# A change to a kernel

A Trainium2 kernel in raw Bass. Each change is traced through the code before it is run; then its result is given, and at the end why.

## The inputs

From the reference program:

~~~python
D_MODEL = 2048
BATCH = 1
SEQ = 256
DEPTH = 1
HEAD_DIM = 64
N_HEADS_SWA = 16
N_KV_SWA = 2
N_HEADS_FOX = 16
WINDOW = 128
BLOCK = 128
D_FF = 5632
CONV_WIDTH = 3
EPS = 1e-6
D_SWA = N_HEADS_SWA * HEAD_DIM
D_KV_SWA = N_KV_SWA * HEAD_DIM
D_FOX = N_HEADS_FOX * HEAD_DIM
D_MIX = D_SWA + D_FOX
D_IN = D_SWA + 2 * D_KV_SWA + 3 * D_FOX + N_HEADS_FOX
CTX_LEN = 256
GRID_W = 64
N_Q_HEADS = D_MODEL // (2 * HEAD_DIM)
N_KV_HEADS = N_Q_HEADS // 4
ATTN_WIDTH = N_Q_HEADS * HEAD_DIM
KV_WIDTH = N_KV_HEADS * HEAD_DIM
POOL_WINDOWS = (2, 4, 8, 16)
POOL_GROUPS = len(POOL_WINDOWS)
POOL_WIDTH = D_MODEL - ATTN_WIDTH
POOL_GROUP_DIM = POOL_WIDTH // POOL_GROUPS
MIX_WIDTH = ATTN_WIDTH + POOL_WIDTH
IN_WIDTH = ATTN_WIDTH + 2 * KV_WIDTH + POOL_WIDTH
D_FF_2 = 4 * D_MODEL
ROPE_BASE = 10000.0
N_MOD = 6
NEG_INF = -1e30
_drawn_inputs = setup_inputs
def setup_inputs(seed=0):
    out = dict(first_inputs(seed))
    for name, value in second_inputs(seed + 1).items():
        if name != "x":
            out[name + "_2"] = value
    return out
def setup_inputs(seed=0):
    import zlib
    import numpy as np
    out = dict(_drawn_inputs(seed))
    spreads = {}
    factors = {'conv_b': 3.515,
     'ctx_2': 6.005,
     'norm_attn_w_2': 8.0,
     'norm_mlp_w_2': 8.0,
     'b_ada_2': 2.928,
     'attn_sink_2': 8.0,
     'pool_scale_2': 4.858,
     'final_norm_w_2': 2.91}
    for name, (base, spread) in spreads.items():
        noise = np.random.default_rng([zlib.crc32(name.encode()), seed]).standard_normal(out[name].shape)
        drawn = base * np.exp(spread * noise) if base else spread * noise
        out[name] = __import__('jax').numpy.asarray(drawn.astype(out[name].dtype))
    for name, factor in factors.items():
        out[name] = (out[name] * factor).astype(out[name].dtype)
    return out
~~~

## The kernel

This version passes the check below. Parts that the changes do not touch are left out, as marked.

~~~python
from contextlib import ExitStack
import numpy as np
import concourse.bass as bass
from concourse import mybir
F32 = mybir.dt.float32
F32R = mybir.dt.float32r
ALU = mybir.AluOpType
ACT = mybir.ActivationFunctionType
AX_X = mybir.AxisListType.X
P = 128
TOK = 256
NB = TOK // P
D = 2048
# ... lines 14 to 16 left out
EPS = 1e-6
N = 512
CK = N // P
LOADK = 4
STEPK = 2
# ... lines 22 to 29 left out
W_IN2 = 2560
# ... lines 31 to 33 left out
GROUPS2 = 4
# ... lines 35 to 45 left out
PV = DH + 1
# ... lines 47 to 49 left out
FIRST_LOAD, FIRST_EVAC = {}, {}
_l = _e = 0
for _name, _n, _per in PHASES:
    FIRST_LOAD[_name], FIRST_EVAC[_name] = _l, _e
    _l += _n * _per
# ... lines 55 to 60 stand in the diff
    p = np.arange(P)[:, None]
    c = np.arange(TOK)[None, :]
# ... lines 63 to 84 left out
        lo, hi = np.clip(q - w // 2, 0, TOK), np.clip(q - w // 2 + w, 0, TOK)
        pool[:, g, :] = ((s >= lo) & (s < hi)) / (hi - lo).astype(np.float32) - (s == q)
    return t, np.ascontiguousarray(pool.reshape(NB, P, len(WINDOWS) * TOK).transpose(1, 0, 2))
def build(nc, a):
    ctx = ExitStack()
    base = (nc.sbuf_base + 63) // 64 * 64
    top = [base]
    at = {}
    def region(name, size):
        at[name] = top[0]
        top[0] += size
    KB_ = 1024
# ... lines 97 to 107 left out
    def place(name, shape, where, off=0, dt=F32):
        return nc.alloc_sbuf_tensor_at(name, shape, dt, offset=at[where] + off)
# ... lines 110 to 117 left out
    raw = place("raw", [P, 8, STEPK, N], "raw")
    w_hi = place("w_hi", [P, 4, STEPK, N], "whi", dt=F32R)
    w_lo = place("w_lo", [P, 4, STEPK, N], "wlo", dt=F32R)
    h_hi = place("h_hi", [P, KT, TOK], "h", dt=F32R)
    h_lo = place("h_lo", [P, KT, TOK], "h", 16 * KB_, F32R)
# ... lines 123 to 132 left out
    u_buf = place("u_buf", [P, NB, N], "tmp")
    conv = place("conv", [P, CK, TOK], "tmp", 4 * KB_)
# ... lines 135 to 157 left out
    pt2 = place("pt2", [P, 4, N], "tmp")
    tab2 = place("tab2", [P, C_END - C_MASK], "tmp", 8 * KB_)
# ... lines 160 to 165 stand in the diff
    junk = place("junk", [P, N], "tmp", 8 * KB_)
    stage = place("stage", [P, 7, P], "y", 4 * KB_)
    consts = small("consts", [P, P + 8])
    ident, qscale = consts[:, 0:P], consts[:, P:P + 8]
# ... lines 170 to 175 left out
    adac = small("adac", [P, 8, KT])
    silu = small("silu", [P, 2, KT])
    comb = small("comb", [P, KT])
# ... lines 179 to 181 left out
    ssq = small("ssq", [P, 8])
    xx = small("xx", [P, NB])
    dots = small("dots", [P, 2, NB, 4])
    sums = small("sums", [P, 4])
    unused = small("unused", [P, 1])
    rstd = small("rstd", [P, 4])
    rstdx = small("rstdx", [P, NB])
    rstdc = small("rstdc", [P, NB])
    sq = small("sq", [P, NB, 4])
# ... lines 191 to 203 left out
    G = ctx.enter_context(nc.psum_tensor("G", [P, 4, N], F32))
# ... lines 205 to 211 left out
    hi_ready, lo_ready, step_done = sem("hi_ready"), sem("lo_ready"), sem("step_done")
    bank_evac = sem("bank_evac")
    turned, up_read = sem("turned"), sem("up_read")
# ... lines 215 to 221 left out
    squared, mean_ready, root_ready, rstd_ready = sem("squared"), sem("mean_ready"), sem("root_ready"), sem("rstd_ready")
    xn_act, xn_dve, prep_turned, tmp_act, tmp_dve, prep_hi, h_ready = (
        sem("xn_act"), sem("xn_dve"), sem("prep_turned"), sem("tmp_act"), sem("tmp_dve"), sem("prep_hi"), sem("h_ready"))
    x_new, crossed, block_done = sem("x_new"), sem("crossed"), sem("block_done")
    vchain = sem("vchain")
    row_full, x_again, ctx_in, tab1_in, tab2_in, pool_in, final_in = (
        sem("row_full"), sem("x_again"), sem("ctx_in"), sem("tab1_in"), sem("tab2_in"), sem("pool_in"), sem("final_in"))
# ... lines 229 to 238 left out
    g_turned, g_copied, g_stored = sem("g_turned"), sem("g_copied"), sem("g_stored")
# ... lines 240 to 248 left out
    w_ada = tiles(a["w_ada_2"][0])
    def tokens(t):
# ... lines 251 to 267 stand in the diff
        return src.rearrange("p (g d) -> p g d", d=DH).unsqueeze(2).broadcast_to([P, n, 2, DH])
# ... lines 269 to 275 left out
    NARROW = 7
# ... lines 277 to 436 left out
    def _(act):
# ... lines 438 to 440 left out
        def square(src, total, out=junk):
            if taken[0]:
                act.wait_ge(squared, taken[0])
            act.activation(out[:], src, ACT.Square, accum_out=total).then_inc(squared, 1)
            taken[0] += 1
# ... lines 446 to 454 stand in the diff
            def scale(q):
                cols = slice(q * UCOLS, q * UCOLS + UCOLS)
                act.activation(dst[:, 0, cols], src[:, 0, cols], ACT.Copy, scale=r(q)).then_inc(xn_act, 1)
            return scale
        def high(name, q, gain, hi, k0=0):
# ... lines 460 to 468 left out
        def high_shifted(name, q, gain, shift, hi):
            act.wait_ge(prep_turned, PREP[name] + q + 1)
            if q >= 2:
                act.wait_ge(h_ready, PREP[name] + q - 1)
            for j in range(2):
                k = 2 * q + j
                ins = act.activation(split_tmp(q)[:, TOK * j:TOK * j + TOK], bank(q)[:, TOK * j:TOK * j + TOK], ACT.Identity,
                                     scale=gain[:, k:k + 1], bias=shift[:, k:k + 1])
# ... lines 477 to 487 stand in the diff
                if s + k < STEPS:
                    hi(s + k, d)
        def body(s, d=0, post=None, n=8):
            his(s + 3, 3, d)
            if post:
                post[0]()
            his(s + 6, 1, d)
            if post:
                post[1]()
            his(s + 7, n - 4, d)
        def evac(dst, parity, func=ACT.Copy, width=N, s=None, d=0, scaled=False):
# ... lines 499 to 505 left out
        s0 = 2 * FIRST_LOAD["in1"]
# ... lines 507 to 534 left out
        s0 = 2 * FIRST_LOAD["in1"]
# ... lines 536 to 608 left out
        s0 = 2 * FIRST_LOAD["out1"]
        scale = scale_rows(o1, o1, lambda q: rstd[:, q // 4 * NB:q // 4 * NB + 1])
# ... lines 611 to 647 left out
        def begin(s, high, scale=lambda q: None):
# ... lines 649 to 687 left out
        def y_squares(c):
            act.wait_ge(bank_evac, FIRST_EVAC["down1c"] + 2 * c + 2)
            squares(c, lambda b: y[:, b, c * N:c * N + N])
            act.wait_ge(crossed, c + 1)
            squares(c, lambda b: y[:, b, c * N:c * N + N], sums=dots[:, 0])
        def ctx_squares(g):
            squares(g, lambda b: cx[:, b, g * N:g * N + N], sums=sqc)
        ctx_scale = scale_rows(cx, cx, lambda q: rstdc[:, 0:1])
        def down_body(s, c):
# ... lines 697 to 729 stand in the diff
            if g == "a":
# ... lines 731 to 748 left out
            for c in range(1, 4):
                if n == 6:
# ... lines 751 to 772 stand in the diff
            dst = q2t[:, 4 * g:4 * g + 2, :] if g < 2 else k2t[:, 2 * (g - 2), :].rearrange("p (a n) -> p a n", a=2)
            act.activation(dst, tt((7 + g) % 2)[:, 0:2, :], ACT.Copy).then_inc(qk_act, 1)
# ... lines 775 to 825 left out
        s0 = 2 * FIRST_LOAD["out2"]
        for q in range(4):
            high("out2", q, None, h_hi)
        for q in range(4, UNITS):
            hi(s0 + q - 1)
            high("out2", q, gains[:, POOL_S:], h_hi, 8)
# ... lines 832 to 847 stand in the diff
                act.wait_ge(turned, u + 1 + du)
                act.wait_ge(a_ready, u + du)
                act.activation(conv[:], tt(0), ACT.Square).then_inc(up_read, 1)
            return square, lambda: None
        def group2(s, u, d, du, begun=False, last=False):
            for c in range(4):
                if c == 0 and begun:
                    his(s + 8, 3)
                else:
                    body(s + 8 * c, d, post2(u + c - 1, du) if c else None)
                up_evac(c, s + 8 * c + 8, d, ACT.Relu)
            for c in range(4):
                body(s + 32 + 8 * c, d, None if c else post2(u + 3, du))
                if last and c:
                    new_squares("final")(c - 1)
        group2(s0, u0, 0, 0, begun=True)
        with act.Fori(0, GROUPS2 - 2) as g:
# ... lines 865 to 875 stand in the diff
    @block.vector
    def _(dve):
        chain = [0]
        def link(ins):
            chain[0] += 1
            ins.then_inc(vchain, 1)
            dve.wait_ge(vchain, chain[0])
        def lo(s, d=0, width=N):
# ... lines 884 to 891 stand in the diff
        def ada_op(run, k, d=0, dt=0):
# ... lines 893 to 913 left out
        def ada_finish(q):
            dve.wait_ge(ada_summed, q + 2)
            part, bufs = ADA_ORDER[q]
            dve.tensor_tensor(adac[:, part, :], T[:, 3, 0:KT], bada[:, KT * part:KT * part + KT], ALU.add)
            if len(bufs) == 2:
# ... lines 919 to 934 stand in the diff
                cols = slice(q * UCOLS, q * UCOLS + UCOLS)
                for b in blocks:
                    ins = dve.tensor_scalar(dst[:, b, cols], src[:, b, cols], r(q, b), None, ALU.mult)
                ins.then_inc(xn_dve, 1)
            return scale
        def low(name, q, gain, hi, lo_out, k0=0):
            dve.wait_ge(prep_hi, PREP[name] + q + 1)
            if gain is None:
                ins = dve.tensor_tensor(pair_of(lo_out, q), bank(q), pair_of(hi, q).bitcast(F32), ALU.subtract)
            else:
                for j in range(2):
                    k = 2 * q + j
                    ins = dve.scalar_tensor_tensor(out=lo_out[:, k, :], in0=bank(q)[:, TOK * j:TOK * j + TOK],
# ... lines 948 to 953 stand in the diff
        dve.memset(ones_col[:], 1.0)
        dve.wait_ge(pre_turned, 1)
        dve.tensor_copy(premix[:], G[:, 3, 0:KT]).then_inc(pre_ready, 1)
        dve.wait_ge(pre_ready, 1)
        s0 = 2 * FIRST_LOAD["in1"]
# ... lines 959 to 1104 left out
        scale = scale_rows(o1, o1, lambda q, b: rstd[:, q // 4 * NB + b:q // 4 * NB + b + 1])
# ... lines 1106 to 1110 left out
        s0 = 2 * FIRST_LOAD["out1"]
# ... lines 1112 to 1124 left out
        def weighed(c, b):
            dve.tensor_tensor(y[:, b, c * N:c * N + N], G[:, 2 * (c % 2) + b, :], row[:, c * N:c * N + N],
                              ALU.mult).then_inc(bank_evac, 1)
# ... lines 1128 to 1145 left out
        def residual(q, z=None):
            cols = slice(q * UCOLS, q * UCOLS + UCOLS)
            for b in range(NB):
                src = y[:, b, cols] if z is None else z(b)
                ins = dve.scalar_tensor_tensor(out=x[:, b, cols], in0=src, scalar=rstd[:, b:b + 1], in1=x[:, b, cols],
                                               op0=ALU.mult, op1=ALU.add)
            ins.then_inc(x_new, 1)
# ... lines 1153 to 1176 left out
        def body(s, d=0, post=None, n=8, adas=(), k0=0):
            adas = list(adas)
            for k in range(k0, n):
                lo(s + 3 + k, d)
                if post and k == 2:
                    post[0]()
                elif post and k == 3:
                    post[1]()
                elif not post or k >= 4:
                    left = n - k if not post else n - max(k, 4)
                    for _ in range(-(-len(adas) // left)):
                        ada_op(*adas.pop(0))
# ... lines 1189 to 1211 left out
        def down_evac(c, e, d=0):
            dve.wait_ge(step_done, e + d)
            for b in range(NB):
                dve.tensor_tensor(y[:, b, c * N:c * N + N], y[:, b, c * N:c * N + N], G[:, 2 * (c % 2) + b, :],
                                  ALU.add).then_inc(bank_evac, 1)
# ... lines 1217 to 1231 stand in the diff
            if c == 1:
                los(s + 3, 3)
# ... lines 1234 to 1238 left out
            elif c == 2:
                los(s + 3, 3)
# ... lines 1241 to 1256 stand in the diff
            link(dve.tensor_tensor(dst[:], dst[:], gains[:, norm:norm + KT], ALU.mult))
        tile = 0
        for g, n, run_up, run_down, fin_up, fin_down in (("a", 8, 4, 5, None, 1), ("b", 8, 7, 8, 2, 3),
# ... lines 1260 to 1280 left out
            for c in range(4):
# ... lines 1282 to 1286 left out
                if n == 8 or c < 3:
# ... lines 1288 to 1322 stand in the diff
            cols = slice(DH * first, DH * (first + heads))
# ... lines 1324 to 1326 left out
            for s in range(2):
                ins = dve.tensor_tensor(rot5[:, :, :, s, :], qk5[:, :, :, 1 - s, :],
# ... lines 1329 to 1337 left out
        s0 = 2 * FIRST_LOAD["in2"]
# ... lines 1339 to 1381 left out
        s0 = 2 * FIRST_LOAD["out2"]
# ... lines 1383 to 1387 left out
        for c in range(4):
            if c == 0:
# ... lines 1390 to 1396 stand in the diff
                for b in range(NB):
# ... lines 1398 to 1416 stand in the diff
                dve.tensor_copy(a_hi[:, 4 * c:4 * c + 4, :], conv[:]).then_inc(a_first, 1)
                dve.wait_ge(a_first, u + 1 + du)
                dve.tensor_tensor(a_lo[:, 4 * c:4 * c + 4, :], conv[:], a_hi[:, 4 * c:4 * c + 4, :].bitcast(F32),
                                  ALU.subtract).then_inc(a_ready, 1)
            return lambda: None, split
        def group2(s, u, d, du, first=0, dk=0, dt=0, begun=False, last=False):
# ... lines 1423 to 1427 left out
            for c in range(4):
# ... lines 1429 to 1434 left out
                elif c < 3:
                    down_evac(c, s + 32 + 8 * c + 8, d)
                    dve.wait_ge(bank_evac, FIRST_EVAC["mlp2"] + 16 * GROUPS2 - 8 + 2 * c + 2)
                    gated(c)
# ... lines 1439 to 1454 stand in the diff
            ins = dve.tensor_tensor(x[:, :, cols], x[:, :, cols], y[:, :, cols], ALU.add)
            if c < 3:
                ins.then_inc(x_new, 1)
# ... lines 1458 to 1460 left out
        def weighed_out(cols, blocks):
            n = blocks.stop - blocks.start
            if cols.start == 0:
                dve.wait_ge(final_in, 16)
            dve.tensor_tensor(y[:, blocks, cols], x[:, blocks, cols],
                              final_row[:, cols].unsqueeze(1).broadcast_to([P, n, N]), ALU.mult)
        def g_row(half):
            dve.wait_ge(row_full, 64)
            dve.wait_ge(row_summed, half + 1)
            for c in (2 * half, 2 * half + 1):
                ins = dve.tensor_tensor(row[:, c * N:c * N + N], row[:, c * N:c * N + N], T[:, 2 + c % 2, :], ALU.add)
            ins.then_inc(row_added, 1)
            dve.wait_ge(row_added, half + 1)
        s0, u0 = 2 * FIRST_LOAD["mlp2"], UP0["mlp2"]
        dve.wait_ge(y_zero, 2)
        group2(s0, u0, 0, 0, begun=True)
# ... lines 1477 to 1484 stand in the diff
    @block.tensor
    def _(pe):
        def step(s, parity, acts, kt, first, last, ready=None, d=0, width=N):
            pe.wait_ge(hi_ready, s + 1 + d)
# ... lines 1489 to 1496 stand in the diff
                        ah, al = hi[:, kt + j, b * P:b * P + P], lo[:, kt + j, b * P:b * P + P]
# ... lines 1498 to 1502 left out
        def steps(s, k0, k1, parity, acts, ready, e=None, d=0, de=0, per=8, width=N):
            if k0 == 0 and e is not None and not (isinstance(e, int) and e <= 0):
                pe.wait_ge(bank_evac, e + de)
            for k in range(k0, k1):
                step(s + k, parity, acts, STEPK * k, k == 0, k == per - 1, ready(k), d, width)
        def prepped(name):
            return lambda k: (h_ready, PREP[name] + k + 1)
        H, A = [(h_hi, h_lo)], [(a_hi, a_lo)]
# ... lines 1511 to 1529 left out
        def begin(name, src, s, parity, ready):
            turns(name, src, 0, 3)
            steps(s, 0, 1, parity, H, ready)
            turns(name, src, 3, 5)
            steps(s, 1, 2, parity, H, ready)
            turns(name, src, 5, 7)
            steps(s, 2, 3, parity, H, ready)
            turns(name, src, 7, 8)
        def last_steps(s, acts, kt, ready):
# ... lines 1539 to 1542 left out
            for b in range(NB):
                for k in range(2):
                    for j in range(STEPK):
# ... lines 1546 to 1551 left out
                        mm = pe.matmul(G[:, 2 + b, :], al, wh, start=False, stop=last)
                    if b == 1:
# ... lines 1554 to 1559 stand in the diff
                               ones_col[:], start=True, stop=True)
            if q == 0 or c == len(accs(q)) - 1:
                mm.then_inc(ada_summed, 1)
# ... lines 1563 to 1584 left out
        s0, r = 2 * FIRST_LOAD["in1"], prepped("in1")
# ... lines 1586 to 1705 left out
        s0, e0, r = 2 * FIRST_LOAD["out1"], FIRST_EVAC["out1"], prepped("out1")
# ... lines 1707 to 1724 left out
        for g, n, fin_up, fin_down in (("a", 8, None, 1), ("b", 8, 2, 3), ("c", 6, None, 4)):
# ... lines 1726 to 1728 left out
            def ready(k, u0=u0):
                return a_ready, u0 + k + 1
# ... lines 1731 to 1746 left out
            with pe.Fori(0, n // 2 - 2) as i:
# ... lines 1748 to 1765 stand in the diff
        pe.wait_ge(bank_evac, e0 + 4)
# ... lines 1767 to 1844 left out
        s0, e0, r = 2 * FIRST_LOAD["out2"], FIRST_EVAC["out2"], prepped("out2")
        for q, more in enumerate(((4,), (5, 6), (7,))):
            steps(s0, q, q + 1, 0, H, r)
            for m in more:
                mix(m)
# ... lines 1850 to 1857 stand in the diff
                pe.wait_ge(row_added, half)
            for c in range(2):
# ... lines 1860 to 1862 left out
        s0, e0, u0, r = 2 * FIRST_LOAD["mlp2"], FIRST_EVAC["mlp2"], UP0["mlp2"], prepped("up2")
        def group2(s, e, u, d=0, de=0, du=0, begun=2, last=False):
            def ready(k):
                return a_ready, u + k // 2 + 1 + du
            if begun == 2:
                steps(s, 0, 2, 0, H, r, e - 2, d, de)
            for c in range(4):
# ... lines 1870 to 1874 left out
                turn_up(u + c, e + 2 * c + 2, d, du, de)
# ... lines 1876 to 1886 stand in the diff
    ctx.close()
# ... lines 1888 to 1905 left out
~~~

## The check

Each version is built for the chip and then run in the instruction-level simulator with its race detector on. The run must end, and the outputs must be finite and agree with the reference within bounds. A version can fail by a data race, a semaphore race, a deadlock, NaN or inf, wrong values, a read of memory that it has not written, or a refusal by the build. The simulator fills memory that was never written with NaN and refuses most reads of bytes that still belong to an earlier tile. The race detector takes semaphore waits and drains, with what follows from them, as order. Queue order serves between TensorE's matmuls and transposes, except in the row-tile case below; on another engine it does not order a compute instruction's write after an earlier compute instruction's read, whatever the distance. It also counts as data races, when nothing orders them, two engines on one PSUM bank and 32-partition quadrant, reads included; two matmuls from different row tiles of one tiling mode into one bank and quadrant; and two Pool instructions in which different Q7 cores both read or both write the same 16 partitions, the cores being counted from each operand's start partition. A wait on an engine's compute instruction covers its earlier compute instructions. Most reads of SBUF or PSUM bytes last written under another tensor's name are refused, padding included.

## Change 1, to the kernel above

~~~diff
--- before.py
+++ after.py
@@ -55,6 +55,16 @@
     _e += 2 * _n + (2 if _name == "in2" else 0)
 LOADS = _l
 STEPS = 2 * LOADS
+IN2, OUT2, UP2 = (2 * FIRST_LOAD[n] for n in ("in2", "out2", "mlp2"))
+SLOT = {s: s % 4 for s in range(STEPS)}
+SLOT |= {IN2 - 6 + k: ("in2", k) for k in range(2)} | {IN2 + 4 + k: ("in2", k) for k in range(2)}
+SLOT |= {UP2 - 8 + k: ("act", k) for k in range(4)} | {UP2 + 4 + k: ("act", k) for k in range(2)}
+SLOT |= {STEPS - 8 + k: ("h", k) for k in range(4)}
+BEFORE, _last = {}, {}
+for _s in range(STEPS):
+    BEFORE[_s] = _last.get(SLOT[_s])
+    _last[SLOT[_s]] = _s
+PARTS = ((0, 0), (0, 1), (0, 2), (1, 0), (1, 1), (1, 2), (0, 3), (1, 3))
 UP0 = {"up1a": 0, "up1b": 8, "up1c": 16, "mlp2": 22}
 def constants():
     t = np.zeros((P, C_END), np.float32)
@@ -160,6 +170,11 @@
     rot = place("rot", [P, 20, DH], "tmp", 13 * KB_)
     MASK2, COS2, SIN2 = 0, C_COS - C_MASK, C_SIN - C_MASK
     dup1 = place("dup1", [P, NB, 2, 2, DH], "x")
+    in2_spare = ([place("in2_hi0", [P, STEPK, N], "act", 12 * KB_, F32R)[:], place("in2_hi1", [P, STEPK, N], "ada", 20 * KB_, F32R)[:]],
+                 [place("in2_lo0", [P, STEPK, N], "act", 28 * KB_, F32R)[:],
+                  place("in2_lo1", [P, NB, W_IN2], "ada", dt=F32R)[:, :, 0:N]])
+    act_spare = place("act_hi", [P, 4, STEPK, N], "act", dt=F32R), place("act_lo", [P, 4, STEPK, N], "act", 16 * KB_, F32R)
+    h_spare = place("spare_hi", [P, 4, STEPK, N], "h", dt=F32R), place("spare_lo", [P, 4, STEPK, N], "h", 16 * KB_, F32R)
     dup2 = place("dup2", [P, 2 * NB, KV2, 2, DH], "tmp")
     cx = p2[:, :, N:]
     final_row = place("final_row", [P, D], "ada")
@@ -251,17 +266,30 @@
         return t[0].rearrange("(b p) n -> p b n", p=P)
     C_C, C_CTX, PRE_MIX, GRP, PRE_FFN, NORM_A, NORM_M, POOL_S = [16 * i for i in range(8)]
     PREP = {"in1": 0, "out1": 8, "up1": 16, "in2": 24, "ctx": 32, "out2": 40, "up2": 48}
-    NORMED = {"out1": 0, "ctx": 8, "in2": 16, "up2": 24}
+    NORMED = {"out1": 0, "ctx": 8, "in2": 16, "up2": 20}
     SHIFTED = {"in2": 0, "ctx": 8, "up2": 16}
     X_NEW = {"up1": 0, "in2": 8, "out2": 16, "final": 21}
-    STAT = {"in1": 0, "out1a": 1, "out1b": 2, "y1": 3, "up1": 4, "ctx": 5, "y2": 6, "in2": 7, "up2": 8, "final": 9}
-    SQUARED = {"in1": 8, "out1a": 12, "out1b": 16, "y1": 24, "up1": 32, "ctx": 48, "y2": 55, "in2": 56, "up2": 64, "final": 72}
+    STAT = {"in1": 0, "out1a": 1, "out1b": 2, "y1": 3, "up1": 4, "ctx": 5, "y2_0": 6, "in2_0": 7, "y2_1": 8, "in2_1": 9,
+            "up2_0": 10, "up2_1": 11, "final_0": 12, "final_1": 13}
+    SQUARED = {"in1": 8, "out1a": 12, "out1b": 16, "y1": 24, "up1": 32, "ctx": 44, "y2_0": 53, "in2_0": 54, "y2_1": 55,
+               "in2_1": 56, "up2_0": 63, "up2_1": 64, "final_0": 71, "final_1": 72}
     UNITS = 8
     UCOLS = 2 * P
     def bank(q):
         return T[:, q % 4, :]
     def split_tmp(q):
         return conv[:, 2 * (q % 2):2 * (q % 2) + 2, :].rearrange("p a b -> p (a b)")
+    def halves(s):
+        kind, k = SLOT[s] if isinstance(SLOT[s], tuple) else ("w", SLOT[s])
+        if kind == "in2":
+            return in2_spare[0][k], in2_spare[1][k]
+        hi, lo = {"w": (w_hi, w_lo), "act": act_spare, "h": h_spare}[kind]
+        return hi[:, k], lo[:, k]
+    def part_of(t, u):
+        b, c = PARTS[u]
+        return t[:, 4 * c:4 * c + 4, b * P:b * P + P]
+    def split_part(u):
+        return conv[:, 2 * (u % 2):2 * (u % 2) + 2, :].rearrange("p a (c n) -> p (a c) n", n=P)
     def pair_of(t, q):
         return t[:, 2 * q:2 * q + 2, :].rearrange("p a b -> p (a b)")
     def twice(src, n):
@@ -446,9 +474,9 @@
         def squares(g, src, out=junk, sums=sq):
             for b in range(NB):
                 square(src(b), sums[:, b, g:g + 1], out)
-        def root(name, at=0):
+        def root(name, at=0, n=NB):
             act.wait_ge(mean_ready, STAT[name] + 1)
-            act.activation(ssq[:, 4 + at:4 + at + NB], ssq[:, at:at + NB], ACT.Sqrt).then_inc(root_ready, 1)
+            act.activation(ssq[:, 4 + at:4 + at + n], ssq[:, at:at + n], ACT.Sqrt).then_inc(root_ready, 1)
         def sqrt_table():
             act.activation(unused[:], ones_col[:], ACT.Sqrt)
         def scale_rows(src, dst, r):
@@ -477,11 +505,22 @@
             ins.then_inc(tmp_act, 1)
             act.wait_ge(tmp_act, SHIFTED[name] + q + 1)
             act.activation(pair_of(hi, q), split_tmp(q), ACT.Copy).then_inc(prep_hi, 1)
+        def high_part(name, u, gain, shift):
+            act.wait_ge(prep_turned, PREP[name] + u + 1)
+            if u >= 2:
+                act.wait_ge(h_ready, PREP[name] + u - 1)
+            for j in range(4):
+                k = 4 * PARTS[u][1] + j
+                ins = act.activation(split_part(u)[:, j, :], bank(u)[:, P * j:P * j + P], ACT.Identity,
+                                     scale=gain[:, k:k + 1], bias=shift[:, k:k + 1])
+            ins.then_inc(tmp_act, 1)
+            act.wait_ge(tmp_act, SHIFTED[name] + u + 1)
+            act.activation(part_of(h_hi, u), split_part(u), ACT.Copy).then_inc(prep_hi, 1)
         def hi(s, d=0, width=N):
             act.wait_ge(raw_full[s % 8], 32 * (s // 8 + 1) + d * 4)
-            if s >= 4:
-                act.wait_ge(step_done, s - 3 + d)
-            act.activation(w_hi[:, s % 4, :, 0:width], raw[:, s % 8, :, 0:width],
+            if BEFORE[s] is not None:
+                act.wait_ge(step_done, BEFORE[s] + 1 + d)
+            act.activation(halves(s)[0][:, :, 0:width], raw[:, s % 8, :, 0:width],
                            ACT.Copy).then_inc(hi_ready, 1)
         def his(s, n, d=0):
             for k in range(n):
@@ -697,33 +736,31 @@
             if c == 1:
                 his(s + 3, 3)
                 y_squares(0)
-                his(s + 6, 3)
+                act.wait_ge(ctx_in, 16)
+                hi(s + 6)
+                ctx_squares(0)
+                hi(s + 7)
+                ctx_squares(1)
+                hi(s + 8)
             elif c == 2:
-                act.wait_ge(ctx_in, 16)
                 hi(s + 3)
-                ctx_squares(0)
+                ctx_squares(2)
                 hi(s + 4)
-                ctx_squares(1)
+                ctx_squares(3)
                 hi(s + 5)
                 y_squares(1)
+                root("ctx")
                 hi(s + 6)
-                ctx_squares(2)
-                hi(s + 7)
-                ctx_squares(3)
-                hi(s + 8)
-            else:
-                hi(s + 3)
-                root("ctx")
-                hi(s + 4)
                 act.wait_ge(rstd_ready, STAT["ctx"] + 1)
                 for q in range(4):
                     ctx_scale(q)
-                hi(s + 5)
-                y_squares(2)
-                hi(s + 6)
+                hi(s + 7)
                 for q in range(4, UNITS):
                     ctx_scale(q)
-                hi(s + 7)
+                hi(s + 8)
+            else:
+                his(s + 3, 3)
+                y_squares(2)
         tile = 0
         for g, n in zip("abc", UPS1):
             s0, u0 = 2 * FIRST_LOAD["up1" + g], UP0["up1" + g]
@@ -751,22 +788,43 @@
                     down_body(s0 + per * c, c)
                 else:
                     body(s0 + per * c, n=per)
-        act.wait_ge(bank_evac, FIRST_EVAC["in2"] - 1)
-        square(y[:, 0, 3 * N:4 * N], sq[:, 0, 3:4])
-        act.wait_ge(crossed, 4)
-        square(u_buf[:, 0, :], dots[:, 0, 0, 3:4])
-        act.wait_ge(bank_evac, FIRST_EVAC["in2"])
-        square(y[:, 1, 3 * N:4 * N], sq[:, 1, 3:4])
-        act.wait_ge(crossed, 5)
-        square(u_buf[:, 1, :], dots[:, 0, 1, 3:4])
-        root("y2")
-        root("in2")
-        scale = scale_rows(x, y, lambda q: rstdx[:, 0:1])
-        act.wait_ge(rstd_ready, STAT["in2"] + 1)
-        def in2_scale(q):
-            act.wait_ge(x_new, X_NEW["in2"] + q + 1)
-            scale(q)
-        begin(2 * FIRST_LOAD["in2"], lambda q: high_shifted("in2", q, comb, adac[:, 0, :], h_hi), in2_scale)
+        def y2_squares(b):
+            act.wait_ge(bank_evac, FIRST_EVAC["in2"] - 1 + b)
+            square(y[:, b, 3 * N:4 * N], sq[:, b, 3:4])
+            act.wait_ge(crossed, 4 + b)
+            square(u_buf[:, b, :], dots[:, 0, b, 3:4])
+        def in2_scale(u):
+            cols = slice(PARTS[u][1] * N, PARTS[u][1] * N + N)
+            act.wait_ge(x_new, X_NEW["in2"] + u + 1)
+            act.activation(y[:, 0, cols], x[:, 0, cols], ACT.Copy, scale=rstdx[:, 0:1]).then_inc(xn_act, 1)
+        def in2_high(u):
+            high_part("in2", u, comb, adac[:, 0, :])
+        y2_squares(0)
+        root("y2_0", 0, 1)
+        hi(IN2)
+        root("in2_0", 0, 1)
+        act.wait_ge(rstd_ready, STAT["in2_0"] + 1)
+        in2_scale(0)
+        in2_scale(1)
+        in2_high(0)
+        hi(IN2 + 1)
+        in2_scale(2)
+        y2_squares(1)
+        in2_high(1)
+        hi(IN2 + 2)
+        root("y2_1", 1, 1)
+        in2_high(2)
+        root("in2_1", 1, 1)
+        his(IN2 + 3, 2)
+        in2_high(3)
+        hi(IN2 + 5)
+        in2_scale(6)
+        in2_high(4)
+        in2_high(5)
+        in2_high(6)
+        hi(IN2 + 6)
+        in2_high(7)
+        hi(IN2 + 7)
         s0 = 2 * FIRST_LOAD["in2"]
         def turned_qk(g):
             act.wait_ge(qk_turned, 7 + g + 1)
@@ -832,16 +890,38 @@
         for c in range(4):
             if c == 0:
                 his(s0 + 7, 4)
+            elif c < 3:
+                body(s0 + 8 * c)
             else:
-                if c == 3:
-                    sqrt_table()
-                body(s0 + 8 * c, n=7 if c == 3 else 8)
+                sqrt_table()
+                his(s0 + 8 * c + 3, 5)
+            if c:
                 new_squares("out2")(c - 1)
-        for b in range(NB):
-            act.wait_ge(x_new, X_NEW["out2"] + 3 + b + 1)
+        def x_square(name, b):
+            act.wait_ge(x_new, X_NEW[name] + 3 + b + 1)
             square(x[:, b, 3 * N:4 * N], sq[:, b, 3:4])
-        root("up2")
-        begin(2 * FIRST_LOAD["mlp2"], lambda q: high_shifted("up2", q, comb, adac[:, 3, :], h_hi))
+        def up2_high(u):
+            high_part("up2", u, comb, adac[:, 3, :])
+        x_square("out2", 0)
+        root("up2_0", 0, 1)
+        up2_high(0)
+        hi(UP2)
+        up2_high(1)
+        hi(UP2 + 1)
+        up2_high(2)
+        hi(UP2 + 2)
+        x_square("out2", 1)
+        root("up2_1", 1, 1)
+        hi(UP2 + 3)
+        hi(UP2 + 4)
+        up2_high(3)
+        hi(UP2 + 5)
+        up2_high(4)
+        up2_high(5)
+        up2_high(6)
+        hi(UP2 + 6)
+        up2_high(7)
+        hi(UP2 + 7)
         s0, u0 = 2 * FIRST_LOAD["mlp2"], UP0["mlp2"]
         def post2(u, du):
             def square():
@@ -865,11 +945,9 @@
             group2(s0 + 64, u0 + 4, g * 64, g * 4)
         group2(s0 + 64 * (GROUPS2 - 1), u0 + 4 * (GROUPS2 - 1), 0, 0, last=True)
         for b in range(NB):
-            act.wait_ge(x_new, X_NEW["final"] + 3 + b + 1)
-            square(x[:, b, 3 * N:4 * N], sq[:, b, 3:4])
-        root("final")
-        act.wait_ge(rstd_ready, STAT["final"] + 1)
-        for b in range(NB):
+            x_square("final", b)
+            root(f"final_{b}", b, 1)
+            act.wait_ge(rstd_ready, STAT[f"final_{b}"] + 1)
             for c in (1, 3):
                 act.activation(y[:, b, c * N:c * N + N], y[:, b, c * N:c * N + N], ACT.Copy,
                                scale=rstdx[:, b:b + 1]).then_inc(out_act, 1)
@@ -884,8 +962,9 @@
             if s >= STEPS:
                 return
             dve.wait_ge(hi_ready, s + 1 + d)
-            dve.tensor_tensor(w_lo[:, s % 4, :, 0:width], raw[:, s % 8, :, 0:width],
-                              w_hi[:, s % 4, :, 0:width].bitcast(F32), ALU.subtract).then_inc(lo_ready, 1)
+            whole, rest = halves(s)
+            dve.tensor_tensor(rest[:, :, 0:width], raw[:, s % 8, :, 0:width],
+                              whole[:, :, 0:width].bitcast(F32), ALU.subtract).then_inc(lo_ready, 1)
         def los(s, n, d=0):
             for k in range(n):
                 lo(s + k, d)
@@ -919,16 +998,17 @@
                 dve.tensor_tensor(adac[:, 6 + part, :], T[:, 3, KT:2 * KT], bada[:, KT * part:KT * part + KT], ALU.add)
             dve.memset(ones_again[:], 1.0).then_inc(ada_col, 1)
             dve.wait_ge(ada_col, q + 1)
-        def root(name, dst, width=D, at=0, parts=slice(0, 4), keep=None, sums=sq, meanwhile=None):
-            k, cols = STAT[name], slice(at, at + NB)
+        def root(name, dst, width=D, at=0, parts=slice(0, 4), keep=None, sums=sq, meanwhile=None, blocks=slice(0, NB)):
+            k, n = STAT[name], blocks.stop - blocks.start
+            cols = slice(at, at + n)
             dve.wait_ge(squared, SQUARED[name])
             raw_sums = ssq[:, cols] if keep is None else keep
-            link(dve.tensor_reduce(raw_sums, sums[:, :, parts], AX_X, ALU.add))
+            link(dve.tensor_reduce(raw_sums, sums[:, blocks, parts], AX_X, ALU.add))
             dve.tensor_scalar(ssq[:, cols], raw_sums, 1.0 / width, EPS, ALU.mult, ALU.add).then_inc(mean_ready, 1)
             if meanwhile is not None:
                 meanwhile()
             dve.wait_ge(root_ready, k + 1)
-            dve.reciprocal(dst, ssq[:, 4 + at:4 + at + NB]).then_inc(rstd_ready, 1)
+            dve.reciprocal(dst, ssq[:, 4 + at:4 + at + n]).then_inc(rstd_ready, 1)
             dve.wait_ge(rstd_ready, k + 1)
         def scale_rows(src, dst, r, blocks=(1,)):
             def scale(q):
@@ -948,6 +1028,9 @@
                                                    scalar=gain[:, k - k0:k - k0 + 1], in1=hi[:, k, :].bitcast(F32),
                                                    op0=ALU.mult, op1=ALU.subtract)
             ins.then_inc(h_ready, 1)
+        def low_part(name, u):
+            dve.wait_ge(prep_hi, PREP[name] + u + 1)
+            dve.tensor_tensor(part_of(h_lo, u), split_part(u), part_of(h_hi, u).bitcast(F32), ALU.subtract).then_inc(h_ready, 1)
         def low_shifted(name, q, hi, lo_out):
             dve.wait_ge(prep_hi, PREP[name] + q + 1)
             dve.tensor_tensor(pair_of(lo_out, q), split_tmp(q), pair_of(hi, q).bitcast(F32), ALU.subtract).then_inc(h_ready, 1)
@@ -1217,15 +1300,15 @@
         def times_row(c):
             if c == 0:
                 dve.wait_ge(row_full, 32)
-            dve.wait_ge(squared, SQUARED["up1"] + (2, 10, 18)[c])
+            dve.wait_ge(squared, SQUARED["up1"] + (2, 14, 18)[c])
             cols = slice(c * N, c * N + N)
             dve.tensor_tensor(y[:, :, cols], y[:, :, cols], row[:, cols].unsqueeze(1).broadcast_to([P, NB, N]),
                               ALU.mult).then_inc(crossed, 1)
             dve.wait_ge(crossed, c + 1)
             for b in range(NB):
                 cross(c, b, y[:, b, cols])
-        def cross(c, b, z):
-            link(dve.tensor_tensor_reduce(out=conv[:, 0:2, :].rearrange("p a b -> p (a b)"), in0=z, in1=x[:, b, c * N:c * N + N],
+        def cross(c, b, z, out=conv[:, 0:2, :].rearrange("p a b -> p (a b)")):
+            link(dve.tensor_tensor_reduce(out=out, in0=z, in1=x[:, b, c * N:c * N + N],
                                           scale=2.0, scalar=0.0, op0=ALU.mult, op1=ALU.add,
                                           accum_out=dots[:, 1, b, c:c + 1]))
         def down_body(s, c):
@@ -1241,16 +1324,17 @@
                 times_row(1)
                 dve.wait_ge(g_turned, 1)
                 dve.tensor_copy(grow[:], T[0:16, 3, 0:P]).then_inc(g_copied, 1)
-                los(s + 6, 3)
-            else:
-                lo(s + 3)
                 root("ctx", rstdc[:], sums=sqc)
-                los(s + 4, 2)
-                times_row(2)
                 lo(s + 6)
-                for q in range(UNITS):
+                for q in range(4):
                     ctx_scale(q)
                 lo(s + 7)
+                for q in range(4, UNITS):
+                    ctx_scale(q)
+                lo(s + 8)
+            else:
+                los(s + 3, 3)
+                times_row(2)
         ctx_scale = scale_rows(cx, cx, lambda q, b: rstdc[:, b:b + 1])
         def combine(dst, norm, part):
             link(dve.tensor_scalar(dst[:], adac[:, part, :], 1.0, None, ALU.add))
@@ -1288,35 +1372,77 @@
                     down_evac(c, s0 + per * c + per)
                 if c == 0 and fin_down is not None:
                     ada_finish(fin_down)
-        for b in range(NB):
+        def y2_sum(b):
             if b == 0:
                 dve.wait_ge(block_done, 2)
             else:
-                dve.wait_ge(step_done, 2 * FIRST_LOAD["in2"])
+                dve.wait_ge(step_done, IN2)
             dve.tensor_tensor(y[:, b, 3 * N:4 * N], y[:, b, 3 * N:4 * N], G[:, 2 + b, :], ALU.add).then_inc(bank_evac, 1)
             dve.wait_ge(bank_evac, FIRST_EVAC["in2"] - NB + b + 1)
             dve.tensor_tensor(u_buf[:, b, :], y[:, b, 3 * N:4 * N], row[:, 3 * N:4 * N], ALU.mult).then_inc(crossed, 1)
             dve.wait_ge(crossed, 3 + b + 1)
-            cross(3, b, u_buf[:, b, :])
-        root("y2", rstd[:, 0:NB])
-        dve.wait_ge(squared, SQUARED["in2"])
-        r = rstd[:, 0:NB]
-        link(dve.tensor_reduce(sums[:], dots[:].rearrange("p k b c -> p (k b) c"), AX_X, ALU.add))
-        for more in (sums[:, NB:2 * NB], xx[:]):
-            for b in range(NB):
-                ins = dve.scalar_tensor_tensor(out=sums[:, b:b + 1], in0=sums[:, b:b + 1], scalar=r[:, b:b + 1],
-                                               in1=more[:, b:b + 1], op0=ALU.mult, op1=ALU.add)
-            link(ins)
-        dve.tensor_scalar(ssq[:, 0:NB], sums[:, 0:NB], D * EPS, 1.0 / D, ALU.max, ALU.mult).then_inc(mean_ready, 1)
-        dve.wait_ge(root_ready, STAT["in2"] + 1)
-        dve.reciprocal(rstdx[:], ssq[:, 4:4 + NB]).then_inc(rstd_ready, 1)
-        dve.wait_ge(rstd_ready, STAT["in2"] + 1)
-        def in2_rows(q):
-            residual(q, (lambda b: u_buf[:, b, (q - 6) * UCOLS:(q - 5) * UCOLS]) if q >= 6 else None)
-            dve.wait_ge(x_new, X_NEW["in2"] + q + 1)
-            in2_scale(q)
-        in2_scale = scale_rows(x, y, lambda q, b: rstdx[:, b:b + 1])
-        begin(2 * FIRST_LOAD["in2"], in2_rows, lambda q: low_shifted("in2", q, h_hi, h_lo))
+        def y2_cross(b):
+            cross(3, b, u_buf[:, b, :], G[:, 1, :])
+        def y2_root(b, meanwhile=None):
+            root(f"y2_{b}", rstd[:, b:b + 1], at=b, blocks=slice(b, b + 1), meanwhile=meanwhile)
+        def in2_root(b, meanwhile=None):
+            name, mine = f"in2_{b}", slice(b, b + 1)
+            dve.wait_ge(squared, SQUARED[name])
+            link(dve.tensor_reduce(sums[:].rearrange("p (k b) -> p k b", b=NB)[:, :, b], dots[:, :, b, :], AX_X, ALU.add))
+            for more in (sums[:, NB + b:NB + b + 1], xx[:, mine]):
+                link(dve.scalar_tensor_tensor(out=sums[:, mine], in0=sums[:, mine], scalar=rstd[:, mine],
+                                              in1=more, op0=ALU.mult, op1=ALU.add))
+            dve.tensor_scalar(ssq[:, mine], sums[:, mine], D * EPS, 1.0 / D, ALU.max, ALU.mult).then_inc(mean_ready, 1)
+            if meanwhile is not None:
+                meanwhile()
+            dve.wait_ge(root_ready, STAT[name] + 1)
+            dve.reciprocal(rstdx[:, mine], ssq[:, 4 + b:4 + b + 1]).then_inc(rstd_ready, 1)
+            dve.wait_ge(rstd_ready, STAT[name] + 1)
+        def in2_rows(u):
+            b, c = PARTS[u]
+            cols = slice(c * N, c * N + N)
+            z = y[:, b, cols] if c < 3 else u_buf[:, b, :]
+            dve.scalar_tensor_tensor(out=x[:, b, cols], in0=z, scalar=rstd[:, b:b + 1], in1=x[:, b, cols],
+                                     op0=ALU.mult, op1=ALU.add).then_inc(x_new, 1)
+            dve.wait_ge(x_new, X_NEW["in2"] + u + 1)
+            if b:
+                scale_part(u)
+        def scale_part(u):
+            b, c = PARTS[u]
+            cols = slice(c * N, c * N + N)
+            dve.tensor_scalar(y[:, b, cols], x[:, b, cols], rstdx[:, b:b + 1], None, ALU.mult).then_inc(xn_dve, 1)
+        def in2_low(u):
+            low_part("in2", u)
+        y2_sum(0)
+        y2_cross(0)
+        y2_root(0)
+        in2_root(0)
+        in2_rows(0)
+        lo(IN2)
+        in2_rows(1)
+        in2_low(0)
+        lo(IN2 + 1)
+        in2_rows(2)
+        y2_sum(1)
+        in2_low(1)
+        lo(IN2 + 2)
+        y2_cross(1)
+        y2_root(1, lambda: in2_low(2))
+        in2_root(1, lambda: lo(IN2 + 3))
+        in2_rows(3)
+        lo(IN2 + 4)
+        in2_rows(4)
+        in2_low(3)
+        lo(IN2 + 5)
+        in2_rows(5)
+        in2_rows(6)
+        in2_low(4)
+        in2_low(5)
+        in2_rows(7)
+        in2_low(6)
+        lo(IN2 + 6)
+        in2_low(7)
+        lo(IN2 + 7)
         cos = tab2[:, COS2:COS2 + 2 * DH].rearrange("p (b d) -> p b d", b=NB)
         sin = tab2[:, SIN2:SIN2 + 2 * DH].rearrange("p (b r s d) -> p b r s d", b=NB, r=2, s=2)
         def rotate(b, first, heads, done):
@@ -1390,7 +1516,7 @@
                 los(s0 + 7, 4)
                 dve.wait_ge(row_full, 48)
             else:
-                los(s0 + 8 * c + 3, 7 if c == 3 else 8)
+                los(s0 + 8 * c + 3, 5 if c == 3 else 8)
             cols = slice(c * N, c * N + N)
             if c < 3:
                 dve.wait_ge(step_done, s0 + 8 * c + 8)
@@ -1398,19 +1524,45 @@
                     weighed(c, b)
                 dve.wait_ge(bank_evac, FIRST_EVAC["out2"] + 2 * c + 2)
                 dve.tensor_tensor(x[:, :, cols], x[:, :, cols], y[:, :, cols], ALU.add).then_inc(x_new, 1)
+        combine(comb, NORM_M, 4)
+        def x_sum(b):
+            cols = slice(3 * N, 4 * N)
+            if b == 0:
+                dve.wait_ge(block_done, 3)
             else:
-                combine(comb, NORM_M, 4)
-                for b in range(NB):
-                    if b == 0:
-                        dve.wait_ge(block_done, 3)
-                    else:
-                        dve.wait_ge(step_done, s0 + 32)
-                    weighed(c, b)
-                    dve.wait_ge(bank_evac, FIRST_EVAC["out2"] + 6 + b + 1)
-                    dve.tensor_tensor(x[:, b, cols], x[:, b, cols], y[:, b, cols], ALU.add).then_inc(x_new, 1)
-        root("up2", rstdx[:])
-        begin(2 * FIRST_LOAD["mlp2"], scale_rows(x, y, lambda q, b: rstdx[:, b:b + 1], (0, 1)),
-              lambda q: low_shifted("up2", q, h_hi, h_lo))
+                dve.wait_ge(step_done, UP2)
+            weighed(3, b)
+            dve.wait_ge(bank_evac, FIRST_EVAC["out2"] + 6 + b + 1)
+            dve.tensor_tensor(x[:, b, cols], x[:, b, cols], y[:, b, cols], ALU.add).then_inc(x_new, 1)
+        def up2_low(u):
+            low_part("up2", u)
+        x_sum(0)
+        root("up2_0", rstdx[:, 0:1], blocks=slice(0, 1))
+        scale_part(0)
+        scale_part(1)
+        scale_part(2)
+        up2_low(0)
+        lo(UP2)
+        up2_low(1)
+        lo(UP2 + 1)
+        up2_low(2)
+        lo(UP2 + 2)
+        x_sum(1)
+        root("up2_1", rstdx[:, 1:2], at=1, blocks=slice(1, 2), meanwhile=lambda: lo(UP2 + 3))
+        scale_part(3)
+        scale_part(4)
+        lo(UP2 + 4)
+        scale_part(5)
+        up2_low(3)
+        lo(UP2 + 5)
+        up2_low(4)
+        scale_part(6)
+        up2_low(5)
+        scale_part(7)
+        up2_low(6)
+        lo(UP2 + 6)
+        up2_low(7)
+        lo(UP2 + 7)
         def post2(u, c, du):
             def split():
                 dve.wait_ge(up_read, u + 1 + du)
@@ -1439,16 +1591,6 @@
                     weighed_out(cols, slice(0, NB))
                 else:
                     gated(c)
-                    for b in range(NB):
-                        if b == 0:
-                            dve.wait_ge(block_done, 4)
-                        else:
-                            dve.wait_ge(step_done, STEPS)
-                        weighed(c, b)
-                        dve.wait_ge(bank_evac, FIRST_EVAC["mlp2"] + 16 * GROUPS2 - 1 + b)
-                        dve.tensor_tensor(x[:, b, cols], x[:, b, cols], y[:, b, cols], ALU.add).then_inc(x_new, 1)
-                        dve.wait_ge(x_new, X_NEW["final"] + 3 + b + 1)
-                        weighed_out(cols, slice(b, b + 1))
         def gated(c):
             cols = slice(c * N, c * N + N)
             link(dve.tensor_tensor(y[:, :, cols], y[:, :, cols], row[:, cols].unsqueeze(1).broadcast_to([P, NB, N]), ALU.mult))
@@ -1477,8 +1619,18 @@
         with dve.Fori(0, GROUPS2 - 2) as g:
             group2(s0 + 64, u0 + 4, g * 64, g * 4, 8, g * 8, g * 4)
         group2(s0 + 64 * (GROUPS2 - 1), u0 + 4 * (GROUPS2 - 1), 0, 0, 8 * (GROUPS2 - 1), last=True)
-        root("final", rstdx[:])
         for b in range(NB):
+            cols = slice(3 * N, 4 * N)
+            if b == 0:
+                dve.wait_ge(block_done, 4)
+            else:
+                dve.wait_ge(step_done, STEPS)
+            weighed(3, b)
+            dve.wait_ge(bank_evac, FIRST_EVAC["mlp2"] + 16 * GROUPS2 - 1 + b)
+            dve.tensor_tensor(x[:, b, cols], x[:, b, cols], y[:, b, cols], ALU.add).then_inc(x_new, 1)
+            dve.wait_ge(x_new, X_NEW["final"] + 3 + b + 1)
+            weighed_out(cols, slice(b, b + 1))
+            root(f"final_{b}", rstdx[:, b:b + 1], at=b, blocks=slice(b, b + 1))
             for c in (0, 2):
                 dve.tensor_scalar(y[:, b, c * N:c * N + N], y[:, b, c * N:c * N + N], rstdx[:, b:b + 1], None,
                                   ALU.mult).then_inc(out_ready, 1)
@@ -1489,8 +1641,9 @@
             pe.wait_ge(lo_ready, s + 1 + d)
             if ready is not None:
                 pe.wait_ge(*ready)
+            whole, rest = halves(s)
             for j in range(STEPK):
-                wh, wl = w_hi[:, s % 4, j, 0:width], w_lo[:, s % 4, j, 0:width]
+                wh, wl = whole[:, j, 0:width], rest[:, j, 0:width]
                 for n, (hi, lo) in enumerate(acts):
                     for b in range(NB):
                         out = G[:, 2 * (parity if n == 0 else 1) + b, 0:width]
@@ -1554,6 +1707,58 @@
                         mm.then_inc(step_done, 1)
                 if b == 0:
                     mm.then_inc(block_done, 1)
+        def block_steps(s, ks, b, parity, acts, last, ready=None, between=lambda k: None):
+            hi, lo = acts
+            for k in ks:
+                if b == 0:
+                    pe.wait_ge(hi_ready, s + k + 1)
+                    pe.wait_ge(lo_ready, s + k + 1)
+                if ready is not None:
+                    pe.wait_ge(*ready(k))
+                whole, rest = halves(s + k)
+                for j in range(STEPK):
+                    ah, al = (t[:, STEPK * k + j, b * P:b * P + P] for t in (hi, lo))
+                    out = G[:, 2 * parity + b, :]
+                    pe.matmul(out, ah, whole[:, j, :], start=k == 0 and j == 0, stop=False)
+                    pe.matmul(out, ah, rest[:, j, :], start=False, stop=False)
+                    mm = pe.matmul(out, al, whole[:, j, :], start=False, stop=k == last and j == STEPK - 1)
+                if b == 1:
+                    mm.then_inc(step_done, 1)
+                elif k == last:
+                    mm.then_inc(block_done, 1)
+                between(k)
+        def last_chunk(s, n, acts, e, ready, between=lambda k: None):
+            pe.wait_ge(bank_evac, e)
+            block_steps(s, range(n), 0, 1, acts, n - 1, ready)
+            block_steps(s, range(n), 1, 1, acts, n - 1, None, between)
+        def turn_part(name, u):
+            b, c = PARTS[u]
+            if name == "in2" and b == 0:
+                pe.wait_ge(xn_act, NORMED[name] + c + 1)
+            elif name == "in2":
+                pe.wait_ge(xn_dve, NORMED[name] + c + 1)
+            else:
+                pe.wait_ge(xn_dve, NORMED[name] + u + 1)
+            if u >= 4:
+                pe.wait_ge(h_ready, PREP[name] + u - 3)
+            for j in range(4):
+                mm = pe.transpose(bank(u)[:, P * j:P * j + P], y[:, b, (4 * c + j) * P:(4 * c + j + 1) * P], ident)
+            mm.then_inc(prep_turned, 1)
+        def first_chunk(name, s, turned):
+            def part(b):
+                return lambda k: (h_ready, PREP[name] + PARTS.index((b, k // 2)) + 1)
+            def blocks(b, ks, *parts):
+                block_steps(s, ks, b, 0, H[0], 7, part(b))
+                for u in parts:
+                    turn_part(name, u)
+            blocks(0, (0, 1), *((2,) if turned < 3 else ()))
+            blocks(0, (2, 3))
+            blocks(0, (4,), 3)
+            blocks(0, (5,), 4, 5)
+            blocks(1, (0, 1), 6)
+            blocks(1, (2, 3), 7)
+            blocks(1, (4, 5))
+            steps(s, 6, 8, 0, H, lambda k: (h_ready, PREP[name] + UNITS))
         def ada_part(q, c, out):
             for t in range(KT):
                 mm = pe.matmul(out[:, t:t + 1], accs(q)[c][:, t // 8, (t % 8) * P:(t % 8 + 1) * P],
@@ -1748,18 +1953,18 @@
                 up_pair(s0 + 16, e0 + 4, u0 + 2, i * 16, i * 4, i * 2)
             up_pair(s0 + 8 * n - 16, e0 + 2 * n - 4, u0 + n - 2, 0, 0, 0, tail=True)
             for c in range(4):
-                steps(sd + per * c, 2 if c == 0 else 0, 4 if n == 6 and c == 3 else per, c % 2, A, ready, ed + 2 * (c - 1), per=per)
                 if n == 6 and c == 3:
-                    last_steps(sd + 22, A[0], 8, ready)
+                    pe.wait_ge(g_copied, 1)
+                    last_chunk(sd + 18, 6, A[0], ed + 4, ready, lambda k: turn_part("in2", k - 4) if k >= 4 else None)
+                else:
+                    steps(sd + per * c, 2 if c == 0 else 0, per, c % 2, A, ready, ed + 2 * (c - 1), per=per)
                 if c == 0 and fin_down is not None:
                     ada_sum(fin_down)
                 if c == 1 and g == "c":
                     pe.wait_ge(ada_col, 5)
                     pe.transpose(T[0:KT, 3, 0:P], adac[:, 2, :], ident).then_inc(g_turned, 1)
-        pe.wait_ge(g_copied, 1)
         s0, e0, r = 2 * FIRST_LOAD["in2"], FIRST_EVAC["in2"], prepped("in2")
-        begin("in2", y, s0, 0, r)
-        steps(s0, 3, 8, 0, H, r)
+        first_chunk("in2", s0, 2)
         for q in range(UNITS):
             turn("ctx", cx, q)
             step(s0 + 8 + q, 1, H, STEPK * q, q == 0, q == 7, None)
@@ -1850,8 +2055,7 @@
         steps(s0, 3, 8, 0, H, r)
         steps(s0 + 8, 0, 8, 1, H, r)
         steps(s0 + 16, 0, 8, 0, H, r, e0 + 2)
-        steps(s0 + 24, 0, 6, 1, H, r, e0 + 4)
-        last_steps(s0 + 30, H[0], 12, r)
+        last_chunk(s0 + 24, 8, H[0], e0 + 4, r, lambda k: turn_part("up2", k - 3) if 3 <= k < 6 else None)
         def row_sum(half):
             pe.wait_ge(ada_used, ADA_END[ADA_RUNS[ADA_LAST][0]])
             if half:
@@ -1876,11 +2080,12 @@
             for c in range(4):
                 if last and c < 2:
                     row_sum(c)
-                steps(s + 32 + 8 * c, 2 if c == 0 else 0, 6 if last and c == 3 else 8, c % 2, A, ready, e + 8 + 2 * (c - 1), d, de)
-            if last:
-                last_steps(s + 62, A[0], 12, ready)
-        begin("up2", y, s0, 0, r)
-        group2(s0, e0, u0, begun=3)
+                if last and c == 3:
+                    last_chunk(s + 56, 8, A[0], e + 12, ready)
+                else:
+                    steps(s + 32 + 8 * c, 2 if c == 0 else 0, 8, c % 2, A, ready, e + 8 + 2 * (c - 1), d, de)
+        first_chunk("up2", s0, 3)
+        group2(s0, e0, u0, begun=8)
         with pe.Fori(0, GROUPS2 - 2) as g:
             group2(s0 + 64, e0 + 16, u0 + 4, g * 64, g * 16, g * 4)
         group2(s0 + 64 * (GROUPS2 - 1), e0 + 16 * (GROUPS2 - 1), u0 + 4 * (GROUPS2 - 1), last=True)
~~~

### Trace

1. Hunks in order.
   - Constants: `SLOT`, `BEFORE`, `PARTS` are added; `SLOT` replaces `s % 4`. New aliases `in2_spare` (act+12K, ada+20K, act+28K, ada+0), `act_spare`, `h_spare`.
   - Tables: `NORMED`, `STAT`, `SQUARED` are renumbered and split per block. Helpers `halves`, `part_of`, `split_part` are added.
   - ACT: `root(n)`, `high_part`, `hi` via `BEFORE`, ctx squares moved earlier, and new in2, up2 and final orders.
   - DVE: `lo` via `halves`, `root(blocks)`, `low_part`, `cross(out=)`, per-block y2/in2/up2/final sequences.
   - PE: `block_steps`, `last_chunk`, `turn_part`, `first_chunk`; `begun=8`.

2. Does any weight slot get overwritten while the second block still needs it?
   - Down1c's last chunk runs steps IN2-6..IN2-1. Slots are (in2,0), (in2,1), then four distinct `s % 4`, six in all. Block 1 alone increments `step_done`, in k order.
   - hi(IN2) waits `BEFORE[IN2]+1` = IN2-3, which is step IN2-4 in block 1. IN2+4 and IN2+5 reuse the in2 spares after IN2-6 and IN2-5. IN2+6 waits for step IN2+2.
   - Out2's last chunk: UP2-8..-5 in act, UP2-4..-1 in w, eight distinct. UP2+4 and UP2+5 follow UP2-8 and UP2-7, and UP2+8 follows UP2.
   - Last chunk: STEPS-8..-5 in h, the rest in w; STEPS-4 waits for STEPS-12. Inside the Fori, groups 1 and 2 look ahead only to plain slots, where `BEFORE` is s-4, so adding `d` is right.

3. First use of a spare has `BEFORE` None. What orders it?
   - For h: hi(STEPS-9) already waited `step_done` STEPS-12, far past the last up step STEPS-33, and DVE follows through `hi_ready`.
   - For act rows 12–15 in down1c: twelve rows are used by six steps, and older readers lie behind earlier `step_done` waits.
   - The a_hi writes of mlp2 come after `up_read`, hence after chunk 0, where act_hi[0:2] was last read.
   - What else lives in ada+20K, or in act during attention, is decided by lines left out. The mixes precede out2's later steps on PE, whose `step_done` ACT has observed by hi(UP2-8).
   - `in2_lo1[:, :, 0:N]` lies beside `cx = p2[:, :, N:]`, not on it. PE reads each alias only after ACT or DVE writes it under that name.

4. Counts of `squared`, from 32.
   - y(0): 34 then 36, and `times_row(0)` wants 34. ctx 0,1 make 40; ctx 2,3 make 44 = `SQUARED["ctx"]`.
   - y(1): 46 (wanted 32+14), then 48. y(2): 50 (32+18), then 52. y2/in2: 53, 54, 55, 56, matching.
   - Out2: 62, 63, 64; final 70, 71, 72. Each agrees.
   - `xn_act` for in2 comes from u=0,1,2,6 (c=0..3), `xn_dve` from u=3,4,5,7. Both reach 20, so `NORMED["up2"]` = 20, and up2's DVE scales run in order u=0..7.
   - `x_new`: out2 reaches 19, then 20 and 21; final waits 25 and 26.

5. Does the in2 interleave deadlock?
   - DVE y2_sum(0) needs `block_done` 2. ACT squares, roots, and hi(IN2) needs only block-1 k=2. PE at k=4 turns part 0 after `xn_act` 17, which needs in2_rows(0); part 1 needs in2_rows(1) after lo(IN2), already supplied.
   - Middle: DVE in2_low(1) needs in2_high(1), behind y2_squares(1), behind y2_sum(1), which DVE issued first. y2_root(1) increments `mean_ready` before `in2_low(2)`; ACT takes that root, then in2_high(2), whose turn follows block-0 steps 0,1 with lo(IN2+1) issued.
   - End: hi(IN2+6) needs block-1 step 2, needing `h_ready` 29 from in2_low(4). Turn 7 needs in2_rows(7), issued before in2_low(6). hi(IN2+7) needs step 3. It drains.

6. The same for up2.
   - up2_high(0) comes before hi(UP2); PE turns part 0 after k=3, and hi(UP2) needs k=4. x_sum(1) needs `step_done` UP2 and sits after lo(UP2+2), whose hi needs k=6.
   - `meanwhile` lo(UP2+3) needs hi after root("up2_1"), which `mean_ready` already allows. Turn 3 follows block-0 step 4, for which lo(UP2+4) precedes up2_low(3). Turns 6 and 7 need `xn_dve` 27 and 28, issued before up2_low(6). No cycle.
   - Prefetch joins up: `his(s0+8*c+3, 5)` ends at UP2-1, and group2 resumes at s+8. Down1c ends at IN2-1.

7. `y2_cross` writes PSUM `G[:, 1, :]` from VectorE. Is the bank free?
   - Operands u_buf and x are SBUF and the output is fp32, so the Trainium skill's PSUM page allows the write. It also warns that two engines on one bank × quadrant collide.
   - Chunk 2's read of bank 1 by `down_evac(2)` precedes on DVE, and queue order would not cover the later write. y2_sum's `wait_ge(bank_evac, FIRST_EVAC["in2"] - NB + b + 1)` does.
   - During cross(0) PE writes bank 3; during cross(1) it may write bank 0 through block 0 of the first chunk. Its first bank 1 write needs `h_ready` 28 from in2_low(3), after `link` in cross(1). The skill's page confines `first_mm` clearing to one bank, so the interleaved groups do not clear each other's bits.

8. WAR on y, conv and T.
   - in2_scale(u) overwrites y[:,0] after `x_new`, past DVE's read. ACT's earlier square read is covered by the next square's wait on `squared`. DVE scale_part on block 1 follows its wait for 55 and 56. In up2, waiting `squared` 63 implies ACT saw `x_new` 20, covering DVE's own add reads.
   - split_part(u) waits `h_ready` u-1, so low_part(u-2) is done. Bank u≥4 waits u-3, meaning part u-4 was read. T bank 3 is guarded by `g_copied`.
   - Part shapes are [P,4,128] on every side.

9. Statistics per block: `ssq`, `rstd` and `rstdx` columns are disjoint by b. in2_0 reuses column 0 after `rstd_ready`, so ACT's write of ssq[:,4] follows DVE's read. sums columns b and 2+b come from `(k b)` with NB=2, and each Horner step is linked. Final: `weighed_out` precedes root, and ACT waits `rstd_ready` for that b.

10. Left out: the load of tab2 over `junk`, ctx's DMA waits, and part of how group2 uses `begun`. Their guards cannot be traced, so they carry the remaining doubt. With `begun=8`, a range from 8 to 8 would be empty, as the finished chunk 0 requires.

11. Weighing: no printed line yields a fault. The riskiest new access is the `G[:, 1, :]` scratch write, closed by the `bank_evac` wait before it and by `part(1)` → `h_ready` 28 after it. The forecast is a pass, with residual risk of a race through an unseen DMA guard.

Verdict before the run: it passes the check (chance of passing: 76 in 100).

### Result

The version passed the check. It also gave the right result on a Trainium2 chip.

## Why change 1 passed

A near version deadlocked:

~~~text
DeadlockException: Deadlock detected!
simulate(): machine quiescent with 18 timeline(s) still parked — deadlock:
  core 0 I-17091: parked on SemWait { wait: SyncWait { sync_type: semaphore, id: 120, ant_name: Some("hi_ready"), wait_mode: sem_ge_imm, wait_value: Some(445), wait_reg: None }, receive_overhead_ns: 12 }
  core 0 I-20462: parked on SemWait { wait: SyncWait { sync_type: semaphore, id: 121, ant_name: Some("lo_ready"), wait_mode: sem_ge_reg, wait_value: None, wait_reg: Some("SP_tmp_1493") }, receive_overhead_ns: 0 }
[cut]
~~~

From that version to this one:

~~~diff
--- before.py
+++ after.py
@@ -914,8 +914,8 @@
         root("up2_1", 1, 1)
         hi(UP2 + 3)
+        hi(UP2 + 4)
         up2_high(3)
-        hi(UP2 + 4)
+        hi(UP2 + 5)
         up2_high(4)
-        hi(UP2 + 5)
         up2_high(5)
         up2_high(6)
@@ -1552,9 +1552,9 @@
         scale_part(3)
         scale_part(4)
-        up2_low(3)
         lo(UP2 + 4)
         scale_part(5)
+        up2_low(3)
+        lo(UP2 + 5)
         up2_low(4)
-        lo(UP2 + 5)
         scale_part(6)
         up2_low(5)
~~~

It holds because, around unit 3 of the second up projection, each engine supplies the weights before asking for the transpose behind them. PE's `first_chunk("up2", s0, 3)` runs `blocks(0, (4,), 3)`, so step UP2+4 precedes turn 3, then `blocks(0, (5,), 4, 5)`, so step UP2+5 precedes turns 4 and 5. `up2_high(3)` waits for `prep_turned` of unit 3. So ACT must issue `hi(UP2 + 4)` before it, and `hi(UP2 + 5)` before `up2_high(4)`. DVE likewise needs `lo(UP2 + 4)` before `up2_low(3)`, and `lo(UP2 + 5)` before `up2_low(4)`.

The near version (hunks 1 and 2) had `up2_high(3)` before `hi(UP2 + 4)`, and `up2_low(3)` before `lo(UP2 + 4)`. ACT waited for turn 3, PE for step UP2+4's weights, which ACT had still to produce. The message's `hi_ready` wait for 445 is likely PE's `s + k + 1` with k = 4, putting UP2 at 440; it names no engine for I-17091. The `lo_ready` wait through `SP_tmp_1493` is likely a weight load stalled downstream.

Deciding rule, from the code: an in-order engine must not wait for something that depends on its own later instruction. Moving only the UP2+4 pair would leave the same cycle at step UP2+5 (not run).

The trace in hindsight. Step 6 decided it: "Turn 3 follows block-0 step 4, for which lo(UP2+4) precedes up2_low(3)". It names the DVE half of the order; it does not state the ACT half, `hi(UP2 + 4)` before `up2_high(3)`, nor the UP2+5 pair. The recounts agree: `squared` 44, 56, 64 and 72, `NORMED["up2"]` 20, `h_ready` 28 and 29, `xn_dve` 27 and 28. Steps 3 and 10 rested on left-out lines: what shares ada+20K and act, the loads, and the use of `begun=8`. The pass settles these for the simulator, and the chip run gave the right result.

To carry over. When weight conversion and activation preparation are interleaved across in-order engines, check for each transpose which matmul step precedes it on TensorE, and that ScalarE and VectorE both issue that step's halves before waiting on that transpose.
